# A change to a kernel

A Trainium2 kernel in raw Bass. Each change is traced through the code before it is run; then its result is given, and at the end why.

## The inputs

From the reference program:

~~~python
D_MODEL = 1024
BATCH = 1
SEQ = 256
DEPTH = 4
N_MIXERS = 3
HEAD_DIM = 64
ROT_DIM = HEAD_DIM // 4
ROPE_THETA = 500000.0
NORM_EPS = 1e-6
D_FF = 4 * D_MODEL
DIFF_HEADS = D_MODEL // (2 * HEAD_DIM)
DIFF_QK_WIDTH = DIFF_HEADS * 2 * HEAD_DIM
DIFF_V_DIM = 2 * HEAD_DIM
DIFF_IN = 2 * DIFF_QK_WIDTH + DIFF_HEADS * DIFF_V_DIM
DENSE_Q_BLOCK = 128
MOBA_HEADS = D_MODEL // HEAD_DIM
MOBA_BLOCK = 256
MOBA_TOPK = 3
MOBA_Q_CHUNK = 32
MOBA_IN = 3 * MOBA_HEADS * HEAD_DIM
SWA_HEADS = D_MODEL // HEAD_DIM
SWA_KV_HEADS = SWA_HEADS // 8
SWA_WINDOW = 128
SWA_Q_BLOCK = SWA_WINDOW
SWA_IN = (SWA_HEADS + 2 * SWA_KV_HEADS) * HEAD_DIM
N_DIFF = (DEPTH + 2) // 3
N_MOBA = (DEPTH + 1) // 3
N_SWA = DEPTH // 3
DEPTH_2 = 2
D_MIX = D_MODEL
CONV_WIDTH = D_MIX // 4
CONV_GROUPS = 4
CONV_K = 31
MLA_HEADS = 8
MLA_NOPE = 64
MLA_ROPE = 32
MLA_QK = MLA_NOPE + MLA_ROPE
MLA_V = 64
MLA_WIDTH = MLA_HEADS * MLA_V
Q_LORA = 768
KV_LORA = 256
ROPE_THETA_2 = 10000.0
Q_BLOCK = 128
def setup_inputs(seed=0):
    out = dict(first_inputs(seed))
    for name, value in second_inputs(seed + 1).items():
        if name != "x":
            out[name + "_2"] = value
    return out
def setup_inputs(seed=0):
    import zlib
    import numpy as np
    out = dict(_drawn_inputs(seed))
    spreads = {}
    factors = {'conv_b_2': 4.944,
     'conv_ln_g_2': 4.622,
     'conv_ln_b_2': 8.0,
     'conv_pw_b_2': 6.974,
     'q_norm_g_2': 8.0,
     'kv_norm_g_2': 3.597,
     'qk_q_g_2': 8.0,
     'qk_k_g_2': 8.0,
     'sg_ln_g_2': 8.0,
     'sg_ln_b_2': 8.0,
     'branch_norm_g_2': 2.853}
    for name, (base, spread) in spreads.items():
        noise = np.random.default_rng([zlib.crc32(name.encode()), seed]).standard_normal(out[name].shape)
        drawn = base * np.exp(spread * noise) if base else spread * noise
        out[name] = __import__('jax').numpy.asarray(drawn.astype(out[name].dtype))
    for name, factor in factors.items():
        out[name] = (out[name] * factor).astype(out[name].dtype)
    return out
~~~

## The kernel

This version passes the check below. Parts that the changes do not touch are left out, as marked.

~~~python
import math
from contextlib import ExitStack
import concourse.bass as bass
import numpy as np
from concourse import mybir
FP32 = mybir.dt.float32
FP32R = mybir.dt.float32r
INT32 = mybir.dt.int32
BF16 = mybir.dt.bfloat16
ALU = mybir.AluOpType
ACT = mybir.ActivationFunctionType
AXIS = mybir.AxisListType
P = 128
SEQ, D = 256, 1024
TT = SEQ // P
KT = D // P
FF = 4 * D
DEPTH, DEPTH_2 = 4, 2
HEAD = 64
# ... lines 20 to 23 left out
BANK = 512
SLOT = 4096
SLOTS = 3
CONV_K = 31
# ... lines 28 to 43 left out
BLOCK_PAIR = [2, 3, 2, 3, 2, 3, 2, 3, 2, 3, 3, 3]
# ... lines 45 to 50 left out
ROWS_A = [("conv_w_2", DEPTH_2 * CONV_K * 2), ("conv_b_2", DEPTH_2 * 2)]
ROWS_B = [("attn_norm_g", DEPTH * KT), ("mlp_norm_g", DEPTH * KT), ("diff_subln_g", 2), ("norm_g_2", DEPTH_2 * KT),
# ... lines 53 to 55 left out
N_ROWS_B = sum(n for _, n in ROWS_B)
ROW_AT = {}
# ... lines 58 to 60 left out
        ROW_AT[_name] = _at
# ... lines 62 to 70 left out
class Tally:
    def __init__(self, sem):
        self.sem, self.n = sem, 0
    def one(self, k=1):
        self.n += k
        return self.sem, k
    def after(self, k=1):
        self.n += k
        return self.sem, self.n
    def now(self, back=0):
        return self.sem, self.n - back
HEAD_PAIRS = 8
# ... lines 83 to 89 stand in the diff
def bank_uses(mixer, launch):
    scores = [f"{what}{hp}" for hp in range(HEAD_PAIRS) if hp != SCORES_APART for what in ("scores", "turn")]
    uses = {1: ["heads0"], 2: ["in2"] + ["late_rows"] * launch + ["heads1", "in4"], 3: ["in1"] + ["late"] * launch + ["in3", "heads2", "in5", "heads3"], 0: scores}
    uses[3] += [f"scores{SCORES_APART}", f"turn{SCORES_APART}"]
# ... lines 94 to 116 left out
class Tallies:
    def __init__(self, sems):
        self.of = {name: Tally(s) for name, s in sems.items()}
# ... lines 120 to 122 left out
        self.block = 0
# ... lines 124 to 126 left out
def build(nc, a, out):
    ctx = ExitStack()
    with ctx:
        def sb(name, shape, dt=FP32):
            return ctx.enter_context(nc.sbuf_tensor(name, shape, dt))
        sb("before_operands", [P, 96])
        low_parts = ExitStack()
        wlo = low_parts.enter_context(nc.sbuf_tensor("wlo", [P, SLOTS, SLOT], FP32R))
        low_parts.close()
        raw = sb("raw", [P, SLOTS, SLOT])
        whi = sb("whi", [P, SLOTS, SLOT], FP32R)
        h = sb("h", [P, TT, D])
        xparts = sb("xparts", [P, KT, 2, SEQ], FP32R)
        xhi, xlo = xparts[:, :, 0, :], xparts[:, :, 1, :]
# ... lines 141 to 146 left out
        sm = sb("sm", [P, 2, 2, 384])
# ... lines 148 to 166 left out
        ident_b = sb("ident_b", [P, P], BF16)
        causal = sb("causal", [P, 384], BF16)
# ... lines 169 to 209 left out
        flat_sm, flat_pT = (x[:, :, :, :].rearrange("p a b c -> p (a b c)") for x in (sm, pT))
# ... lines 211 to 218 left out
        pair = [ctx.enter_context(nc.psum_tensor(f"pair{i}", [P, 2, BANK], FP32)) for i in range(4)]
        sem_names = ["raw_loaded0", "raw_loaded1", "raw_loaded2", "hi_split", "lo_split", "block_used",
                     "filled0", "filled1", "filled2", "filled3", "filled4", "filled5", "filled6", "filled7", "filled8",
                     "filled9",
# ... lines 223 to 229 stand in the diff
                     "v_centred", "vln_ready", "branches_ready", "y_ready", "stored"]
        sems = {n: ctx.enter_context(nc.semaphore(n)) for n in sem_names}
        def tallies():
            return Tallies(sems)
        def slot(buf, s, T, w):
            return buf[:, s, 0:T * w].rearrange("p (t n) -> p t n", t=T)
        def halves(n):
            return [slice(0, n // 2), slice(n // 2, n)]
        def first_part(i):
            n = KT * BANK // FIRST_PARTS
            return slice(i * n, (i + 1) * n)
        def block_plan():
            full, plan = KT * BANK, []
            for mixer in MIXERS:
                plan += [(KT * w, 1 if mixer == "swa" else 2) for _, w in in_blocks(mixer)] + [(full, 1)] * (2 + 2 * (FF // BANK))
            for _ in range(DEPTH_2):
                plan += [(T * w, 1) for _, _, T, w in BLOCKS_2] + [(full, 2), (full, 1)]
            return plan
        def gain(name, layer, n=KT):
            at = ROW_AT[name] + layer * n
# ... lines 250 to 270 left out
        FIRST_PARTS = 4
        N_FIRST = ROWS_B[0][1]
        rows_first = qbuf[0:N_FIRST, 0, 0:P]
        rows_rest = qbuf[0:N_ROWS_B - N_FIRST, 0, P:2 * P]
        rows_taps = qbuf[:, 0, 2 * P:3 * P]
# ... lines 276 to 458 left out
        def heads(mixer, hp, c):
            if mixer == "mla":
                return [(part[0:QK2, hp % 2, c, :], part[0:QK2, hp % 2, 2 + c, :]) for part in (qk_hi, qk_lo)]
            rows = slice(c * HEAD, (c + 1) * HEAD)
# ... lines 463 to 498 left out
        def block_results(b, tt):
            weights, c0, _, w = BLOCKS_2[b]
            bank = pair[BLOCK_PAIR[b]][:, tt, 0:w]
# ... lines 502 to 535 left out
        block = ctx.enter_context(nc.Block())
        emptied_by_layer, conv_centred = [], []
        @block.scalar
        def _(act):
            t = tallies()
            plan = block_plan()
            def split(some=(0, 1)):
                if not plan:
                    return
                s = t.block % SLOTS
                cols_of, transfers = plan[0]
                if 0 in some:
                    act.wait_ge(*t.loaded[s].after(16 * transfers))
                for half in some:
                    cols = halves(cols_of)[half]
                    act.activation(whi[:, s, cols], raw[:, s, cols], ACT.Copy).then_inc(*t["hi_split"].one())
                if 1 in some:
                    plan.pop(0)
                    t.block += 1
            def split_first(parts):
                for i in parts:
                    act.wait_ge(sems[f"first_loaded{i}"], 32)
                    act.activation(whi[:, 0, first_part(i)], raw[:, 0, first_part(i)], ACT.Copy).then_inc(*t["hi_split"].one())
# ... lines 559 to 571 stand in the diff
                t["block_used"].n += 2
            def turn_split(kts, p, scale_of, x_hi=xhi):
                act.wait_ge(*t.filled[p].after())
                round_tiles(kts, p, scale_of, x_hi)
                t.emptied[p].n += 1
            def round_tiles(kts, p, scale_of, x_hi):
                for j, kt in enumerate(kts):
                    g = scale_of(kt) if scale_of else 1.0
                    act.activation(x_hi[:, kt, :], pair_tile(p, j), ACT.Copy, scale=g).then_inc(*t["xhi_written"].one())
            def sum_squares(parts, at=0, junk=(flat_sm, flat_pT)):
                for n, src in enumerate(parts):
                    if n >= len(junk):
                        act.wait_ge(*t["squares_summed"].now())
                    act.activation(junk[n % len(junk)][:, 0:src.shape[-1]], src, ACT.Square, accum_out=ss[:, at + n:at + n + 1])\
# ... lines 586 to 603 left out
            def norm(g, root=True, fresh=False, waiting=1, launch=False, halves_apart=False):
                for half in range(2):
                    turn_split(range(4 * half, 4 * half + 4), half, g)
                    if launch:
                        split_first(range(2 * half, 2 * half + 2))
                if not fresh:
                    passed()
                    t.emptied[2].n += 1
                    t.emptied[3].n += 1
                if not root:
# ... lines 614 to 619 stand in the diff
                    for _ in range(waiting):
                        split((1,) if halves_apart else (0, 1))
            def queries_out(mixer, g):
                p, pk = head_pairs_of_banks(mixer, g)
                act.wait_ge(*t.filled[p].after())
                for part, q, n in ((0, p, 4), (1, pk, len(turned_keys(mixer, g)))):
# ... lines 626 to 629 left out
                    act.activation(turned_to(qk_hi, part, n), bank_pair(q)[:, 0:n * SEQ], ACT.Copy).then_inc(*t["heads_hi"].one())
# ... lines 631 to 635 left out
            def exponentials(mixer, hp, done):
                b, p = hp % 2, score_pair(mixer, hp)
                act.wait_ge(*t["shift_ready"].after())
                for c in range(2):
                    for tt, cols in ((0, slice(0, P)), (1, slice(P, 3 * P))):
# ... lines 641 to 644 left out
            def probs_out(mixer, hp):
                p = score_pair(mixer, hp)
                if mixer == "mla":
                    act.wait_ge(*t.filled[p].after())
                    act.activation(pT[:, hp % 2, :, :], pair[p][:, :, 0:384], ACT.Copy).then_inc(*t.emptied[p].one())
# ... lines 650 to 701 left out
            def mix_heads(mixer, g_o, launch):
                uses = None
                act.wait_ge(*t["rstd_ready"].after())
                for what, n, *_ in (diff_scalar_steps if mixer == "diff" else moba_scalar_steps)():
# ... lines 706 to 725 left out
                    elif what == "turn":
                        act.wait_ge(*uses.filled[f"turn{n}"])
                        c = slice(0, 1 if mixer == "diff" else 2)
                        act.activation(pT[:, n % 2, c, :], pair[score_pair(mixer, n)][:, c, 0:384], ACT.Copy).then_inc(*uses.empty(f"turn{n}"))
# ... lines 730 to 736 left out
            def mix_swa():
                uses = None
                for what, n, *_ in swa_scalar_steps():
# ... lines 740 to 746 left out
                    elif what == "keys":
                        act.wait_ge(*uses.filled["keys0"])
                        act.activation(swa_keys(qk_hi), half_bank(8), ACT.Copy).then_inc(*t["heads_hi"].one())
                    elif what == "heads":
                        act.wait_ge(*uses.filled[f"heads{n}"])
                        act.activation(swa_queries(qk_hi, n), half_bank(SWA_HEADS_BANK[n]), ACT.Copy).then_inc(*t["heads_hi"].one())
# ... lines 753 to 775 left out
            def mlp():
                def up(j):
                    for part in range(2):
                        used(1)
                        act.activation(rising(part), pair[part][:, :, SEQ:2 * SEQ], ACT.Copy).then_inc(*t["small_copied"].one())
                        t.emptied[part].n += 1
                    for part in range(2):
                        act.wait_ge(*t["squared"].after())
                        act.activation(risen_to(ahi, j % 2, part), risen(part), ACT.Copy).then_inc(*t["ahi_written"].one())
# ... lines 785 to 805 left out
            def second(layer):
# ... lines 807 to 814 left out
                act.wait_ge(sems["tables_loaded"], 16 * TABLES)
                for step in scalar_steps():
# ... lines 817 to 824 left out
                    elif what == "conv_in":
                        act.wait_ge(*t.filled[0].after())
                        act.activation(ypad[:, 1, CONV_K - 1:], pair[0][:, 0, SEQ:], ACT.Copy).then_inc(*t["channels_ready"].one())
                        act.activation(ypad[:, 0, CONV_K - 1:], pair[0][:, 0, 0:SEQ], ACT.Copy).then_inc(*t.emptied[0].one())
# ... lines 829 to 834 left out
                    elif what == "shared":
                        act.wait_ge(*t["rstd_ready"].after())
                        kr = qkv[:, :, KR0:KR0 + ROPE2].unsqueeze(2)
                        act.activation(kfull[:, :, :].rearrange("p t (h d) -> p t h d", d=QK2)[:, :, :, NOPE:QK2],
                                       lanes(kr, [P, TT, H2, ROPE2]), ACT.Copy).then_inc(*t["shared_key_copied"].one())
# ... lines 840 to 901 left out
                        passed()
                    elif what == "split":
                        split((n,))
                    else:
# ... lines 906 to 918 stand in the diff
                    .then_inc(*uses.empty("late"))
                act.wait_ge(*uses.filled["late_rows"])
                act.activation(colsA[:, :], pair[2][:, 0, 0:N_ROWS_A], ACT.Copy)
                act.activation(colsB[:, N_FIRST:], pair[2][:, 1, 0:N_ROWS_B - N_FIRST], ACT.Copy).then_inc(*uses.empty("late_rows"))
            def sines():
                act.wait_ge(*t["angles_ready"].after())
                act.activation(sin1[:, :, :], sin1[:, :, :], ACT.Sin).then_inc(*t["sines_ready"].one())
# ... lines 926 to 934 stand in the diff
            act.wait_ge(*t.emptied[2].now())
# ... lines 936 to 942 stand in the diff
                if mixer == "swa":
                    mix_swa()
                else:
                    mix_heads(mixer, gain_sub(layer // 3) if mixer == "diff" else None, layer == 0)
# ... lines 947 to 950 left out
        @block.tensor
        def _(pe):
            t = tallies()
            def free(p):
                for q in (p,) + SHARED_WITH[p]:
                    if t.emptied[q].n:
                        pe.wait_ge(*t.emptied[q].now())
                t.emptied[p].n += 1
            def products(dst, x, w, first, last):
                (x_hi, x_lo), (w_hi, w_lo) = x, w
# ... lines 961 to 979 stand in the diff
                            pe.wait_ge(*t["lo_split"].after(2))
                        vacate(p)
                    if opening:
                        open_layer(u)
                    tt, k = units[u]
                    tok = slice(tt * P, (tt + 1) * P)
                    m = products(pair[p][:, tt, 0:w], (x[0][:, k0 + k, tok], x[1][:, k0 + k, tok]),
                                 (w_hi[:, k, :], w_lo[:, k, :]), k == 0, k == T - 1)
                    if k == T - 1:
                        m.then_inc(*t["block_used"].one())
                if some[-1] == n - 1:
                    t.block += 1
            def open_layer(u):
                if u in (0, 8):
                    pe.wait_ge(*t["bank_split"].after())
                elif u in (2, 10):
                    turned(u // 8)
                elif u == 4:
                    turn_stream(1)
            def turn_stream(half, fresh=False):
# ... lines 1000 to 1007 left out
            def accumulate(x_hi, x_lo, first, last, order, eighth=None, closing=False, operand=None, tiles=range(4)):
# ... lines 1009 to 1011 left out
                w_hi, w_lo = slot(whi, s, 4, D), slot(wlo, s, 4, D)
                for u in some:
                    n, tt, f = order[u]
                    if order is BY_ENDS and u in ENDS_OPEN:
                        pe.wait_ge(*t["lo_split"].after())
                    if u == 0:
                        if order is not BY_ENDS:
                            pe.wait_ge(*t["lo_split"].after(2))
# ... lines 1020 to 1025 left out
                    cols, tok = slice(n * BANK, (n + 1) * BANK), slice(tt * P, (tt + 1) * P)
                    m = products(pair[2 + n][:, tt, :], (x_hi[:, tiles[f], tok], x_lo[:, tiles[f], tok]),
                                 (w_hi[:, f, cols], w_lo[:, f, cols]), first and f == 0, last and f == 3)
                    if (tt, f) == (TT - 1, 3):
                        m.then_inc(*t["block_used"].one())
# ... lines 1031 to 1042 left out
            def turned(*pairs):
                for p in pairs:
                    pe.wait_ge(*t.emptied[p].now())
            def turn_heads(mixer, g):
                pe.wait_ge(*t["roped"].after())
                for p, tiles, tile in zip(head_pairs_of_banks(mixer, g), (range(4 * g, 4 * g + 4), turned_keys(mixer, g)),
# ... lines 1049 to 1051 left out
                    free(p)
# ... lines 1053 to 1057 left out
            def turn_head_pair(hp):
# ... lines 1059 to 1061 left out
                free(2)
                heads_split[hp] = t.emptied[2].now()
                for part, tile in enumerate((q_tile, k_tile)):
                    for c in range(2):
                        for tt in range(TT):
# ... lines 1067 to 1075 stand in the diff
                    if hp == 3:
                        pe.wait_ge(*t.emptied[5].now())
                        keep_busy(pair[1][:, 1, :], BUSY_SCORES)
                    pe.wait_ge(*heads_split[hp])
# ... lines 1080 to 1084 left out
            def score_products(mixer, hp):
                p = score_pair(mixer, hp)
                for rows, cols, keys in ((slice(P, 2 * P), slice(P, 3 * P), SEQ), (slice(0, P), slice(0, P), P)):
                    for i, j in ((0, 0), (0, 1), (1, 0)):
                        for c in range(2):
                            parts = heads(mixer, hp, c)
                            pe.matmul(pair[p][:, c, cols], parts[i][0][:, rows], parts[j][1][:, 0:keys],
                                      start=(i, j, keys) == (0, 0, SEQ), stop=False)
                masked = slice(0, 3) if mixer == "swa" else slice(0, 3, 2)
                mask = (band if mixer == "swa" else causal)[:, :].rearrange("p (b n) -> p b n", b=3)[:, masked, :]
# ... lines 1095 to 1134 left out
            def ready_probs():
                sem, n = t["p_ready"].now()
                t["p_ready"].n += HEAD_PAIRS
                return lambda hp: (sem, n + hp + 1)
            def mix_heads(mixer, fresh):
                uses = None
                ready = ready_probs()
                def vacant(name):
                    sem, n = uses.vacant[name]
                    if n:
                        pe.wait_ge(sem, n)
# ... lines 1146 to 1152 stand in the diff
                            token_major(2 + n % 2, KT, BANK, 0, rest[0], vacate=lambda p: vacant(f"in{n}"))
                        if n == 2 and rest[0] == EIGHTHS - 1 and fresh:
                            turn_late(uses)
                        if n == 3 and rest[0] == 1 and fresh:
# ... lines 1157 to 1195 left out
            def mix_swa():
                uses, roped = None, t["roped"].n
                t["roped"].n += 3
                def vacant(name):
                    sem, n = uses.vacant[name]
                    if n:
                        pe.wait_ge(sem, n)
                def turned_by(g):
                    return t["roped"].sem, roped + g + 1
# ... lines 1205 to 1275 left out
            def mlp(closing):
                def up(j, opening=False):
                    pe.wait_ge(*t["lo_split"].after(2))
                    s = t.block % SLOTS
                    w_hi, w_lo = slot(whi, s, KT, BANK), slot(wlo, s, KT, BANK)
                    units = [(f, k) for f in (0, 2, 1, 3) for k in range(KT)]
# ... lines 1282 to 1284 left out
                    for u0 in range(0, len(units), run):
# ... lines 1286 to 1297 left out
                        if f // 2 and k == KT - 1:
                            m.then_inc(*t["block_used"].one())
# ... lines 1300 to 1312 left out
            def block_products(layer, b, eighth):
                weights, _, T, w = BLOCKS_2[b]
# ... lines 1315 to 1323 left out
            def second(layer):
                for step in tensor_steps():
# ... lines 1326 to 1373 left out
                    elif what == "out":
                        if step[2] == 0:
                            turned(*((8, 9) if n == 0 else (0,)))
                        accumulate(xhi, xlo, n == 0, n == 1, BY_COLUMNS, step[2], n == 1 and layer < DEPTH_2 - 1,
# ... lines 1378 to 1382 left out
            def turn_late(uses):
                pe.wait_ge(sems["mixing_masked"], 1)
# ... lines 1385 to 1388 left out
                m.then_inc(*uses.fill("late"))
            def turn_late_rows(uses):
                pe.wait_ge(sems["rows_loaded"], 16 * (len(ROWS_A) + len(ROWS_B) - 1))
                pe.wait_ge(*uses.vacant["late_rows"])
# ... lines 1393 to 1406 stand in the diff
                else:
                    mix_heads(mixer, layer == 0)
                mlp(closing=True)
            for layer in range(DEPTH_2):
                second(layer)
                emptied_by_layer.append({p: t.emptied[p].n for p in (2, 3)})
        @block.vector
        def _(dve):
            t = tallies()
            plan = block_plan()
            def step():
                dve.wait_ge(*t["dve_step"].now())
            def chain(m):
                m.then_inc(*t["dve_step"].one())
                step()
            def split(some=(0, 1)):
                if not plan:
                    return
                s = t.block % SLOTS
                for half in some:
                    cols = halves(plan[0][0])[half]
                    dve.wait_ge(*t["hi_split"].after())
                    dve.tensor_tensor(wlo[:, s, cols], raw[:, s, cols], whi[:, s, cols].bitcast(FP32), ALU.subtract)\
                        .then_inc(*t["lo_split"].one())
# ... lines 1431 to 1433 left out
            def split_first(parts):
                for i in parts:
                    dve.wait_ge(*t["hi_split"].after())
                    dve.tensor_tensor(wlo[:, 0, first_part(i)], raw[:, 0, first_part(i)],
                                      whi[:, 0, first_part(i)].bitcast(FP32), ALU.subtract).then_inc(*t["lo_split"].one())
# ... lines 1439 to 1441 left out
            def used(halves_done=2):
                dve.wait_ge(*t["block_used"].after(halves_done))
# ... lines 1444 to 1448 left out
            def tile_lows(kts, p, scale_of, x, by_bank=False):
                for j, kt in enumerate(kts):
                    if j % 2 == 0:
                        dve.wait_ge(*t["xhi_written"].after(2))
# ... lines 1453 to 1455 left out
                    if by_bank and j == 1:
                        m.then_inc(*t["bank_split"].one())
# ... lines 1458 to 1477 left out
            def norm(g, add, root=True, waiting=1, launch=False, halves_apart=False):
                for n in range(2):
                    if add:
                        used(1)
                        add(n)
# ... lines 1483 to 1490 stand in the diff
                    split((0,))
                variances([(TT, D)], root)
                for _ in range(waiting if root else 0):
                    split()
            def rope(view, n, half, tables, place):
                shape = [P, TT, n, half]
                x1, x2 = view(0, half), view(half, 2 * half)
                c1, s2, c2, s1 = [lanes(table.unsqueeze(2), shape) for table in tables]
                size = TT * n * half
                tmp = [place[:, k * size:(k + 1) * size].rearrange("p (t n f) -> p t n f", t=TT, n=n) for k in range(4)]
                for dst, x, y in ((tmp[0], x1, c1), (tmp[1], x2, s2), (tmp[2], x2, c2), (tmp[3], x1, s1)):
                    dve.tensor_tensor(dst, x, y, ALU.mult).then_inc(*t["dve_step"].one())
                step()
                dve.tensor_tensor(x1, tmp[0], tmp[1], ALU.subtract).then_inc(*t["dve_step"].one())
# ... lines 1505 to 1524 left out
            def row_shifts(mixer, hp):
                b, p = hp % 2, score_pair(mixer, hp)
                for tt, cols in ((0, slice(0, P)), (1, slice(P, 3 * P))):
                    dve.tensor_reduce(mx[:, b, :, tt], pair[p][:, :, cols], AXIS.X, ALU.max).then_inc(*t["dve_step"].one())
                step()
                m = mx[:, b, :, :]
                if mixer == "swa":
                    dve.tensor_tensor(m, m, lanes(sinks8[:, 2 * hp:2 * hp + 2].unsqueeze(2), [P, 2, 2]), ALU.max)\
                        .then_inc(*t["dve_step"].one())
# ... lines 1534 to 1540 left out
                if mixer == "swa":
                    ins.then_inc(*t["dve_step"].one())
# ... lines 1543 to 1699 left out
            def add_out(n):
                cols = slice(n * BANK, (n + 1) * BANK)
                dve.tensor_tensor(h[:, :, cols], pair[2 + n][:, :, :], h[:, :, cols], ALU.add).then_inc(*t.emptied[2 + n].one())
            def add_mlp(n):
                cols = slice(n * BANK, (n + 1) * BANK)
# ... lines 1705 to 1802 left out
            def normed_stream():
                dve.wait_ge(sems["gains_loaded"], 16)
# ... lines 1805 to 1808 left out
            def second(layer):
# ... lines 1810 to 1817 left out
                for what, n, *rest in vector_steps():
# ... lines 1819 to 1896 left out
                            turn_split(range(4, 8), 0, g)
                    elif what == "out_results":
                        passed()
                    elif what == "split":
# ... lines 1901 to 1906 stand in the diff
                dve.wait_ge(*uses.emptied["late_rows"])
                own, of_final = (slice(ROW_AT[name], ROW_AT[name] + KT) for name in ("norm_g_2", "final_norm_g"))
                dve.tensor_tensor(colsB[:, own], colsB[:, own], colsB[:, of_final], ALU.mult).then_inc(*t["params_ready"].one())
                for i, init in enumerate(LAMBDA_INIT.values()):
                    at = ROW_AT["diff_subln_g"] + i
                    dve.tensor_scalar(subg[:, i:i + 1], colsB[:, at:at + 1], 1.0 - init, None, ALU.mult)\
                        .then_inc(*t["params_ready"].one())
            def first_parameters():
                dve.wait_ge(sems["params_loaded"], 16 * PARAMS)
                for n in range(2):
                    m = dve.tensor_tensor(lamv[:, 2 * n, :], lamv[:, 2 * n, :], lamv[:, 2 * n + 1, :], ALU.mult)
                chain(m)
                for n in range(2):
                    m = dve.tensor_reduce(lams[:, 2 * n:2 * n + 2], lamv[:, 2 * n, :].rearrange("p (s d) -> p s d", d=HEAD),
                                          AXIS.X, ALU.add)
                chain(m)
                chain(dve.tensor_copy(pos[:, :], pos_i[:, :]))
                for tt in range(TT):
                    m = dve.tensor_scalar(ang[:, tt, :], inv[:, :], pos[:, tt:tt + 1], None, ALU.mult)
                chain(m)
                chain(dve.tensor_scalar(turns_of[:, :, :], ang[:, :, :], 1.0 / (2 * math.pi), ROUND, ALU.mult, ALU.add))
                chain(dve.tensor_scalar(turns_of[:, :, :], turns_of[:, :, :], -ROUND, None, ALU.add))
                for part in TURN_PARTS:
                    chain(dve.scalar_tensor_tensor(out=ang[:, :, :], in0=turns_of[:, :, :], scalar=-part, in1=ang[:, :, :],
                                                   op0=ALU.mult, op1=ALU.add))
                chain(dve.tensor_scalar(cos1[:, :, :], ang[:, :, :], math.pi / 2, None, ALU.add))
                chain(dve.tensor_scalar(turns_of[:, :, :], cos1[:, :, :], math.pi, -2 * math.pi, ALU.is_gt, ALU.mult))
                chain(dve.tensor_tensor(cos1[:, :, :], cos1[:, :, :], turns_of[:, :, :], ALU.add))
                dve.tensor_scalar(sin1[:, :, :], ang[:, :, :], PI_BELOW, -PI_BELOW, ALU.min, ALU.max).then_inc(*t["dve_step"].one())
                dve.tensor_scalar(cos1[:, :, :], cos1[:, :, :], PI_BELOW, -PI_BELOW, ALU.min, ALU.max).then_inc(*t["angles_ready"].one())
                dve.tensor_scalar(sinks8[:, :], sinks[:, :], 1.0 / SCALE["swa"], None, ALU.mult).then_inc(*t["dve_step"].one())
            def lambdas():
                dve.wait_ge(*t["sines_ready"].after(3))
                chain(dve.tensor_tensor(neglam[:, :], lams[:, 2:4], lams[:, 0:2], ALU.subtract))
                for n, layer in enumerate(LAMBDA_INIT):
                    dve.tensor_scalar(neglam[:, n:n + 1], neglam[:, n:n + 1], -LAMBDA_INIT[layer], None, ALU.add)\
                        .then_inc(*t["dve_step"].one())
                step()
            for layer, mixer in enumerate(MIXERS):
                t.lam = layer // 3
                if mixer == "swa":
                    dve.wait_ge(sems["tables_loaded"], 16 * TABLES)
# ... lines 1949 to 1954 stand in the diff
                else:
                    mix_heads(mixer, gain_sub(t.lam) if mixer == "diff" else None, layer == 0)
                norm(gain("mlp_norm_g", layer), add_out, root=False)
                mlp()
# ... lines 1959 to 1963 left out
        @block.sync
        def _(sp):
            t = tallies()
            def load(src, T, w, by_columns=False):
                s = t.block % SLOTS
                if t.block >= SLOTS:
                    sp.wait_ge(sems["block_used"], 2 * (t.block - SLOTS + 1))
                parts = src if isinstance(src, list) else [src]
                n = T // len(parts)
                for i, part in enumerate(parts):
                    if by_columns:
                        dst = slot(raw, s, T, w)[:, :, i * w // 2:(i + 1) * w // 2]
                    else:
                        dst = slot(raw, s, T, w)[:, i * n:(i + 1) * n, :]
                    sp.dma_start(dst, part).then_inc(*t.loaded[s].one(16))
                t.block += 1
            def tiles(w):
                return w.rearrange("(t p) n -> p t n", p=P)
            def first_loads(w_in):
                rows, kts = D // FIRST_PARTS, KT // FIRST_PARTS
                for i in range(FIRST_PARTS):
                    for half, c0 in enumerate(in_columns(0)):
                        sp.dma_start(slot(raw, 0, KT, BANK)[:, i * kts:(i + 1) * kts, half * 256:(half + 1) * 256],
# ... lines 1987 to 1999 stand in the diff
                        load(tiles(w_in[:, n:n + w]), KT, w)
                    elif t.block == 0:
                        first_loads(w_in)
                    elif t.block == 1:
# ... lines 2004 to 2009 stand in the diff
                    load(tiles(w_out[g * BANK:(g + 1) * BANK, :]), 4, D)
            def mlp_loads(w_up, w_down):
                def up(j):
                    load(tiles(w_up[:, j * BANK:(j + 1) * BANK]), KT, BANK)
                def down(j):
                    load(tiles(w_down[j * BANK:(j + 1) * BANK, :]), 4, D)
# ... lines 2016 to 2022 left out
            for half in range(2):
                cols = slice(half * BANK, (half + 1) * BANK)
                sp.dma_start(h[:, :, cols], a["x"][0][:, cols].rearrange("(t p) n -> p t n", p=P))\
# ... lines 2026 to 2037 left out
            for n in range(2):
                cols = slice(n * BANK, (n + 1) * BANK)
                sp.wait_ge(sems[f"emptied{2 + n}"], emptied_by_layer[-1][2 + n])
                sp.dma_start(out[0][:, cols].rearrange("(t p) n -> p t n", p=P), h[:, :, cols]).then_inc(*t["stored"].one(16))
            sp.wait_ge(*t["stored"].now())
        @block.gpsimd
        def _(pool):
            t = tallies()
            pool.memset(ident[:, :], 0.0).then_inc(*t["pool_step"].one())
            pool.memset(ident_b[:, :], 0.0).then_inc(*t["pool_step"].one())
            pool.memset(causal[:, :], 0.0).then_inc(*t["pool_step"].one())
            pool.memset(band[:, :], 0.0).then_inc(*t["pool_step"].one())
            pool.memset(eps[:, 1:2], QK2 * EPS).then_inc(*t["pool_step"].one())
            pool.memset(gains_c[:, :, :], 1.0).then_inc(*t["pool_step"].one())
            pool.memset(eps[:, 0:1], EPS).then_inc(*t["consts_made"].one())
            pool.wait_ge(*t["pool_step"].now())
            pool.affine_select(out=ident[:, :], in_=ident[:, :], compare_op=ALU.not_equal, fill=1.0, base=0,
                               pattern=[[-1, P]], channel_multiplier=1).then_inc(*t["consts_made"].one())
            pool.affine_select(out=ident_b[:, :], in_=ident_b[:, :], compare_op=ALU.not_equal, fill=1.0, base=0,
                               pattern=[[-1, P]], channel_multiplier=1).then_inc(*t["consts_made"].one())
            for m in (causal, band):
                for at in (0, 2 * P):
                    pool.affine_select(out=m[:, at:at + P], in_=m[:, at:at + P], compare_op=ALU.is_ge, fill=NEG, base=0,
# ... lines 2061 to 2066 stand in the diff
            for n, key in enumerate(LAMBDAS):
# ... lines 2068 to 2074 stand in the diff
            pool.dma_start(swab[:, :], a["swa_b_in"][0].partition_broadcast(P)).then_inc(*t["tables_loaded"].one(16))
            for n, key in enumerate(["cos_2", "sin_2"]):
                pool.dma_start(cs2[:, n, :, :], a[key].rearrange("(t p) n -> p t n", p=P)).then_inc(*t["tables_loaded"].one(16))
            for n, key in enumerate(["qk_q_g_2", "qk_k_g_2"]):
                pool.dma_start(gains_c[0:NOPE, :, n], a[key][:, 0:NOPE].rearrange("l d -> d l"),
                               allow_slow_non_contiguous=True).then_inc(*t["tables_loaded"].one(16))
            pool.wait_ge(*t["mixing_loaded"].now())
            pool.affine_select(out=wsg[:, :, :, :].rearrange("p l g s -> p (l g) s"),
                               in_=wsg[:, :, :, :].rearrange("p l g s -> p (l g) s"), compare_op=ALU.is_ge, fill=0.0, base=0,
                               pattern=[[0, DEPTH_2 * 4], [-1, P]], channel_multiplier=1).then_inc(*t["mixing_masked"].one())
            pool.wait_ge(sems["block_used"], 2 * sum(len(in_blocks(m)) + 2 + 2 * (FF // BANK) for m in MIXERS[:3]))
            pool.dma_start(fing, a["final_norm_g"].partition_broadcast(P)).then_inc(*t["gains_loaded"].one(16))
            for layer in range(DEPTH_2):
                if layer == 0:
                    pool.wait_ge(sems["h_ready"], TT)
                else:
                    for p in (2, 3):
                        pool.wait_ge(sems[f"emptied{p}"], emptied_by_layer[layer - 1][p])
# ... lines 2093 to 2101 left out
                def gain_and_bias(x, gain_name, bias_name, done):
                    pool.tensor_tensor(x, x, lanes(param2(gain_name).unsqueeze(1), [P, TT, CW]), ALU.mult)\
                        .then_inc(*t["pool_step"].one())
                    pool.wait_ge(*t["pool_step"].now())
                    pool.tensor_tensor(x, x, lanes(param2(bias_name).unsqueeze(1), [P, TT, CW]), ALU.add).then_inc(*done.one())
                pool.wait_ge(sems["emptied4"], conv_centred[layer])
# ... lines 2108 to 2134 left out
~~~

## The check

Each version is built for the chip and then run in the instruction-level simulator with its race detector on. The run must end, and the outputs must be finite and agree with the reference within bounds. A version can fail by a data race, a semaphore race, a deadlock, NaN or inf, wrong values, a read of memory that it has not written, or a refusal by the build. The simulator fills memory that was never written with NaN and refuses most reads of bytes that still belong to an earlier tile.

## Change 1, to the kernel above

~~~diff
--- before.py
+++ after.py
@@ -83,7 +83,7 @@
 HEADS_PAIR = (1, 2, 3, 3)
 SCORES_APART = 6
 BUSY_CONV, BUSY_SCORES = 18, 24
-BUSY_LAUNCH = 11
+BUSY_LAUNCH = (13, 4, 5, 13)
 VALUES_BLOCK = (1, 2, 4, 5)
 ROPE_BLOCKS = ((0,), (1, 2), (3,), (4, 5))
 SWA_HEADS_BANK = (4, 5, 6, 7)
@@ -223,7 +223,7 @@
                      "emptied0", "emptied1", "emptied2", "emptied3", "emptied4", "emptied5", "emptied6", "emptied7", "emptied8",
                      "emptied9",
                      "x_loaded0", "x_loaded1", "first_loaded0", "first_loaded1", "first_loaded2", "first_loaded3", "second_loaded0", "second_loaded1", "params_loaded", "tables_loaded", "gains_first", "rows_loaded", "mixing_loaded", "gains_loaded", "spread_loaded",
-                     "pool_step", "consts_made", "mixing_masked", "dve_step", "angles_ready", "sines_ready", "params_ready",
+                     "pool_step", "consts_made", "mixing_masked", "dve_step", "angles_ready", "sines_ready", "params_ready", "warm_ready",
                      "xhi_written", "bank_split", "squares_summed", "var_ready", "log_taken", "guess_ready", "rstd_ready", "sum16_ready", "guess16_ready",
                      "small_copied", "squared", "ahi_written", "alo_written", "roped", "heads_hi", "shift_ready", "sink_ready", "floors_ready", "outputs_squared", "p_ready", "rstd16_ready", "h_ready",
                      "sig_ready", "glu_ready", "channels_ready", "tap_added", "rope_tables", "gains_turned", "shared_key_copied", "heads_squared", "ln_ready", "silu_ready", "zsilu_ready", "q_ready", "k_ready", "k_turned", "gelu_ready",
@@ -559,13 +559,13 @@
                 if parts[-1] == FIRST_PARTS - 1:
                     plan.pop(0)
                     t.block += 1
-            def split_second():
-                for half in range(2):
-                    act.wait_ge(sems[f"second_loaded{half}"], 32)
-                    cols = halves(KT * BANK)[half]
-                    act.activation(whi[:, 1, cols], raw[:, 1, cols], ACT.Copy).then_inc(*t["hi_split"].one())
-                plan.pop(0)
-                t.block += 1
+            def split_second(half):
+                act.wait_ge(sems[f"second_loaded{half}"], 32)
+                cols = halves(KT * BANK)[half]
+                act.activation(whi[:, 1, cols], raw[:, 1, cols], ACT.Copy).then_inc(*t["hi_split"].one())
+                if half:
+                    plan.pop(0)
+                    t.block += 1
             def used(halves_done=2):
                 act.wait_ge(*t["block_used"].after(halves_done))
             def passed():
@@ -614,6 +614,8 @@
                     split()
                 if halves_apart:
                     split((0,))
+                if launch:
+                    split_second(0)
                 sum_squares([h[:, tt, :] for tt in range(TT)])
                 if root:
                     roots([(TT, D)])
@@ -906,13 +908,6 @@
                         mix_tokens("mla", [step])
                 if layer == DEPTH_2 - 1:
                     passed()
-            def load_rows(tile_at, rows, base, sem):
-                for name, n in rows:
-                    v = a[name]
-                    at = ROW_AT[name] - base
-                    flat = {1: v, 2: v.rearrange("a b -> (a b)") if len(v.shape) == 2 else None,
-                            3: v.rearrange("a b c -> (a b c)") if len(v.shape) == 3 else None}[len(v.shape)]
-                    act.dma_start(tile_at[at:at + n, :], flat.rearrange("(r p) -> r p", p=P)).then_inc(*t[sem].one(16))
             def late_columns(uses):
                 act.wait_ge(*uses.filled["late"])
                 act.activation(wsg[:, :, :, :].rearrange("p l g t -> p l (g t)"), pair[3][:, :, :], ACT.Copy)\
@@ -926,9 +921,7 @@
                 act.activation(cos1[:, :, :], cos1[:, :, :], ACT.Sin).then_inc(*t["sines_ready"].one())
                 act.preload_act_table_set(LOG_AND_EXP)
                 act.activation(lams[:, :], lams[:, :], ACT.Exp).then_inc(*t["sines_ready"].one())
-            load_rows(rows_first, ROWS_B[:1], 0, "gains_first")
-            load_rows(rows_rest, ROWS_B[1:], N_FIRST, "rows_loaded")
-            load_rows(rows_taps, ROWS_A, 0, "rows_loaded")
+            act.dma_start(rows_first, a[ROWS_B[0][0]].rearrange("l (r p) -> (l r) p", p=P)).then_inc(*t["gains_first"].one(16))
             act.preload_act_table_set(LOG_AND_EXP)
             act.wait_ge(*t.filled[2].after())
             act.activation(colsB[:, 0:N_FIRST], pair[2][:, 0, 0:N_FIRST], ACT.Copy).then_inc(*t.emptied[2].one())
@@ -936,7 +929,7 @@
             for layer, mixer in enumerate(MIXERS):
                 norm(gain("attn_norm_g", layer), fresh=layer == 0, waiting=1 if layer else 0, launch=layer == 0)
                 if layer == 0:
-                    split_second()
+                    split_second(1)
                     sines()
                 if mixer == "swa":
                     t["rstd_ready"].n += 1
@@ -961,19 +954,41 @@
                 pe.matmul(dst, x_hi, w_hi, start=first, stop=False)
                 pe.matmul(dst, x_hi, w_lo, start=False, stop=False)
                 return pe.matmul(dst, x_lo, w_hi, start=False, stop=last)
-            def token_major(p, T, w, k0=0, eighth=None, opening=False, x=(xhi, xlo), launch=False, vacate=free):
+            def first_block():
+                w_hi, w_lo = slot(whi, 0, KT, BANK), slot(wlo, 0, KT, BANK)
+                free(2)
+                for part in range(FIRST_PARTS):
+                    units = [(tt, k) for tt in range(TT) for k in range(part * KT // FIRST_PARTS, (part + 1) * KT // FIRST_PARTS)]
+                    if part % 2 == 0:
+                        pe.wait_ge(sems["xhi_written"], 2 * part + 4)
+                    pe.wait_ge(sems["hi_split"], part + 1)
+                    for tt, k in units:
+                        pe.matmul(pair[2][:, tt, :], xhi[:, k, tt * P:(tt + 1) * P], w_hi[:, k, :], start=k == 0, stop=False)
+                    if part % 2 == 0:
+                        pe.wait_ge(*t["bank_split"].after())
+                    elif part == 1:
+                        turned(0)
+                    else:
+                        turned(1)
+                    for tt, k in units:
+                        pe.matmul(pair[2][:, tt, :], xlo[:, k, tt * P:(tt + 1) * P], w_hi[:, k, :], start=False, stop=False)
+                    pe.wait_ge(*t["lo_split"].after())
+                    for tt, k in units:
+                        m = pe.matmul(pair[2][:, tt, :], xhi[:, k, tt * P:(tt + 1) * P], w_lo[:, k, :], start=False, stop=k == KT - 1)
+                        if k == KT - 1:
+                            m.then_inc(*t["block_used"].one())
+                t.block += 1
+            def token_major(p, T, w, k0=0, eighth=None, opening=False, x=(xhi, xlo), vacate=free):
                 units = [(tt, k) for tt in range(TT) for k in range(T)]
                 by_halves = T == KT
                 if by_halves:
-                    units.sort(key=lambda u: u[1] // (KT // FIRST_PARTS if launch else KT // 2))
+                    units.sort(key=lambda u: u[1] // (KT // 2))
                 n = len(units)
                 some = range(n) if eighth is None else range(eighth * n // EIGHTHS, (eighth + 1) * n // EIGHTHS)
                 s = t.block % SLOTS
                 w_hi, w_lo = slot(whi, s, T, w), slot(wlo, s, T, w)
                 for u in some:
-                    if launch and u in (0, n // 2):
-                        pe.wait_ge(*t["bank_split"].after())
-                    if by_halves and u % (n // FIRST_PARTS if launch else n // 2) == 0:
+                    if by_halves and u % (n // 2) == 0:
                         pe.wait_ge(*t["lo_split"].after())
                     if u == 0:
                         if not by_halves:
@@ -1067,9 +1082,9 @@
                             at = c * SEQ + tt * P
                             m = pe.transpose(pair[2][0:QK2, part, at:at + P], tile("mla", 2 * hp + c, tt), ident[:, :])
                 m.then_inc(*t.filled[2].one())
-            def keep_busy(bank, times):
+            def keep_busy(bank, times, weights=ident_b[:, :], moving=causal[:, 0:2 * P]):
                 for _ in range(times):
-                    pe.matmul(bank[:, 0:2 * P], ident_b[:, :], causal[:, 0:2 * P], start=True, stop=True)
+                    pe.matmul(bank[:, 0:2 * P], weights, moving, start=True, stop=True)
             def scores(mixer, hp):
                 free(score_pair(mixer, hp))
                 if mixer == "mla":
@@ -1146,7 +1161,10 @@
                 for what, n, *rest in (diff_tensor_steps if mixer == "diff" else moba_tensor_steps)():
                     if what == "in":
                         if n == 0:
-                            token_major(2, KT, BANK, 0, rest[0], opening=not fresh, launch=fresh)
+                            if not fresh:
+                                token_major(2, KT, BANK, 0, rest[0], opening=True)
+                            elif rest[0] == 0:
+                                first_block()
                             if rest[0] == EIGHTHS - 1:
                                 uses = BankUses(t, bank_uses(mixer, fresh))
                         else:
@@ -1393,14 +1411,18 @@
                 n = N_ROWS_B - N_FIRST
                 pe.transpose(pair[2][:, 0, 0:N_ROWS_A], rows_taps, ident[:, :])
                 pe.transpose(pair[2][:, 1, 0:n], rows_rest, ident[0:n, 0:n]).then_inc(*uses.fill("late_rows"))
+            zeros = flat_sm[:, 0:P].bitcast(BF16)
+            pe.wait_ge(*t["warm_ready"].after())
+            keep_busy(pair[3][:, 0, :], BUSY_LAUNCH[0], zeros[:, 0:P], zeros)
             pe.wait_ge(sems["consts_made"], 8)
             pe.wait_ge(sems["gains_first"], 16)
             free(2)
             pe.transpose(pair[2][:, 0, 0:N_FIRST], rows_first, ident[0:N_FIRST, 0:N_FIRST]).then_inc(*t.filled[2].one())
             for half in range(2):
+                keep_busy(pair[3][:, 0, :], BUSY_LAUNCH[1 + half], zeros[:, 0:P], zeros)
                 pe.wait_ge(sems[f"x_loaded{half}"], 16)
                 turn_stream(half, fresh=True)
-            keep_busy(pair[3][:, 0, :], BUSY_LAUNCH)
+            keep_busy(pair[3][:, 0, :], BUSY_LAUNCH[3])
             for layer, mixer in enumerate(MIXERS):
                 if mixer == "swa":
                     mix_swa()
@@ -1483,8 +1505,6 @@
                     turn_split(range(4 * n, 4 * n + 4), n, g, by_bank=True)
                     if launch:
                         split_first(range(2 * n, 2 * n + 2))
-                if launch:
-                    first_parameters()
                 if not root:
                     split()
                 if halves_apart or launch:
@@ -1901,6 +1921,7 @@
                         split((n,))
                     else:
                         mix_tokens("mla", [(what, n, *rest)])
+            dve.memset(flat_sm[:, 0:P], 0.0).then_inc(*t["warm_ready"].one())
             t.filled[2].n += 1
             dve.wait_ge(*t.emptied[2].after())
             def late_parameters(uses):
@@ -1949,6 +1970,7 @@
                 norm(gain("attn_norm_g", layer), add_mlp if layer else None, waiting=1 if layer else 0, launch=layer == 0)
                 if layer == 0:
                     split((1,))
+                    first_parameters()
                     lambdas()
                 if mixer == "swa":
                     mix_swa()
@@ -1987,13 +2009,19 @@
                                      tiles(w_in[i * rows:(i + 1) * rows, c0:c0 + 256])).then_inc(*t[f"first_loaded{i}"].one(16))
                 t.block += 1
             def second_loads(w_in):
-                sp.wait_ge(sems[f"first_loaded{FIRST_PARTS - 2}"], 32)
                 rows, kts = D // 2, KT // 2
                 for i in range(2):
                     for half, c0 in enumerate(in_columns(1)):
                         sp.dma_start(slot(raw, 1, KT, BANK)[:, i * kts:(i + 1) * kts, half * 256:(half + 1) * 256],
                                      tiles(w_in[i * rows:(i + 1) * rows, c0:c0 + 256])).then_inc(*t[f"second_loaded{i}"].one(16))
                 t.block += 1
+            def load_rows(tile_at, rows, base):
+                for name, n in rows:
+                    v = a[name]
+                    at = ROW_AT[name] - base
+                    flat = {1: v, 2: v.rearrange("a b -> (a b)") if len(v.shape) == 2 else None,
+                            3: v.rearrange("a b c -> (a b c)") if len(v.shape) == 3 else None}[len(v.shape)]
+                    sp.dma_start(tile_at[at:at + n, :], flat.rearrange("(r p) -> r p", p=P)).then_inc(*t["rows_loaded"].one(16))
             def loads(mixer, w_in, w_out):
                 for b, (n, w) in enumerate(in_blocks(mixer)):
                     if mixer == "swa":
@@ -2004,6 +2032,9 @@
                         second_loads(w_in)
                     else:
                         load([tiles(w_in[:, c0:c0 + 256]) for c0 in in_columns(b)], KT, w, by_columns=True)
+                        if t.block == SLOTS:
+                            load_rows(rows_rest, ROWS_B[1:], N_FIRST)
+                            load_rows(rows_taps, ROWS_A, 0)
                 out_loads(w_out)
             def out_loads(w_out):
                 for g in range(2):
@@ -2061,6 +2092,7 @@
                                        pattern=[[-1, P]], channel_multiplier=1).then_inc(*t["consts_made"].one())
             pool.affine_select(out=band[:, P:2 * P], in_=band[:, P:2 * P], compare_op=ALU.is_gt, fill=NEG, base=0,
                                pattern=[[1, P]], channel_multiplier=-1).then_inc(*t["consts_made"].one())
+            pool.wait_ge(sems["second_loaded0"], 32)
             pool.dma_start(pos_i[:, :], a["positions"][0].rearrange("(t p) -> p t", p=P),
                            allow_slow_non_contiguous=True).then_inc(*t["params_loaded"].one(16))
             pool.dma_start(inv[:, :], a["inv_freq"].partition_broadcast(P)).then_inc(*t["params_loaded"].one(16))
@@ -2068,7 +2100,7 @@
                 pool.dma_start(lamv[:, n, :], a[key].rearrange("s d -> (s d)").partition_broadcast(P))\
                     .then_inc(*t["params_loaded"].one(16))
             pool.dma_start(sinks[:, :], a["swa_sinks"][0].partition_broadcast(P)).then_inc(*t["params_loaded"].one(16))
-            pool.wait_ge(sems["second_loaded1"], 32)
+            pool.wait_ge(sems["raw_loaded2"], 32)
             for layer in range(DEPTH_2):
                 pool.dma_start(wsg[:, layer, :, :], a["sg_w_2"][layer].rearrange("g t s -> t g s"))\
                     .then_inc(*t["mixing_loaded"].one(16))
~~~

### Trace

1. The diff, in order.
- `BUSY_LAUNCH` becomes a 4-tuple.
- Semaphore `warm_ready` is added.
- ACT `split_second(half)` is split in two: `second_loaded{half}`, raw/whi slot 1, `hi_split`.
- ACT `norm` calls `split_second(0)` before `sum_squares` at launch.
- ACT `load_rows` goes away; one DMA for `rows_first` stays (`gains_first`).
- ACT then calls `split_second(1)`.
- PE gets `first_block`, writing pair[2] from slot 0 and waiting on `xhi_written`, `hi_split`, `bank_split`, emptied0/1 and `lo_split`. `token_major` loses `launch`.
- `keep_busy` takes weights and moving operands.
- `mix_heads` runs block 0 whole at eighth 0.
- PE start: zero matmuls into pair[3][:,0] from flat_sm.
- DVE: `first_parameters` moves after `norm` and `split((1,))`; a memset of flat_sm is added.
- SP: `second_loads` drops a wait; `load_rows` moves here, after block 2.
- Pool: a new wait on `second_loaded0`, and `second_loaded1` is replaced by `raw_loaded2`.

2. The warm-up operand. `sm` is `[P, 2, 2, 384]` FP32, so flat_sm has 1536 columns. `flat_sm[:, 0:P].bitcast(BF16)` is 128 words seen as 256 bf16 elements, weights 128 columns and moving 256. The output `bank[:, 0:2 * P]` is 256 fp32, half a 2 KiB bank. Who writes the bytes first? `dve.memset(flat_sm[:, 0:P], 0.0).then_inc(*t["warm_ready"].one())`, the first work DVE does; PE waits for 1. All 256 elements come from the 128 zeroed words, so no NaN is read. The printed bitcasts elsewhere keep the element size; this one halves it. The semantics of the cast for a smaller type are the only builder dependency here, and nothing printed forbids it.

3. Does ACT overwrite flat_sm while PE reads it? `sum_squares` uses `junk=(flat_sm, flat_pT)`. ACT reaches it after `turn_split` on both halves, each waiting `t.filled[p]`. The zero matmuls with counts 13, 4 and 5 all precede `turn_stream(1, fresh=True)` in PE order. The Trainium skill's TensorE page says matmuls start and end in program order, so filled[1] implies those reads are done. The later 13 matmuls use ident_b and causal, after `consts_made` 8. Closed.

4. Does pair[3] have a reader or another writer this early? Fresh turns use banks of pairs 0 and 1, since `norm` reads them with p = half; the gains turn uses pair[2]. pair[3]'s first listed use is `in1`, which PE itself issues later with start=True. Nothing reads the zero results.

5. Gains. N_FIRST is DEPTH*KT = 32. `a["attn_norm_g"]` [4,1024] rearranged `"l (r p) -> (l r) p"` is [32,128], row-major as the old flatten. One DMA gives 16 and PE waits 16. Agrees.

6. Remaining rows. PE waits `rows_loaded` for `16 * (len(ROWS_A) + len(ROWS_B) - 1)`; SP issues ROWS_B[1:] and ROWS_A, the same count. When does the call run? Block 0 goes to `first_loads`, block 1 to `second_loads`, block 2 to `load`, after which t.block is 3 == SLOTS: once. No later block gives 3 again. SP has no block_used wait before block 3, so the row loads cannot be held by compute. Could they land after something else writes qbuf? Later writers in qbuf are not printed; they had to stay behind PE's reading of the rows in `turn_late_rows`, and that reading waits for the full DMA count. The path is unchanged in kind by a later DMA.

7. `first_block`, part 0: k = 0,1 for tt = 0,1. `xhi_written` ≥ 4: ACT increments once per tile, four in half 0. `hi_split` ≥ 1: `split_first` part 0. Products xhi·whi use start at k == 0, one for each tt; pair[2][:,0] and pair[2][:,1] are distinct 2 KiB banks, so neither start clears the other's bits. Next `bank_split` ≥ 1 covers xlo tiles 0 and 1 (`j == 1`). Then `lo_split` ≥ 1.
Part 1: k = 2,3; `hi_split` ≥ 2; `turned(0)` for xlo 2,3; `lo_split` ≥ 2. Part 2: `xhi_written` ≥ 8, `hi_split` ≥ 3, `bank_split` ≥ 2, `lo_split` ≥ 3. Part 3: `hi_split` ≥ 4, `turned(1)`, `lo_split` ≥ 4; stop at k = 7 on the last product of each bank, two `block_used` increments.

8. Is `turned(0)` meaningful? It waits the PE count of emptied0 after the fresh turn. The lines of `turn_stream` that count are left out, but `open_layer` uses the same `turned(u // 8)` at u = 2, where k is 2, for the same tiles. Should the fresh count be short, would xlo be unprotected in part 1? DVE runs `turn_split` on the whole half before `split_first`, but `lo_split` 2 is waited only after the xlo products; protection would then rest on `lo_split` ≥ 1 from part 0. That increment comes from `split_first(range(0, 2))`, issued after all of half 0's lows on the same in-order DVE. Likewise `lo_split` 3, waited in part 2, follows half 1's lows. So xlo is covered either way.

9. Counters after the block. The old launch form waited `bank_split` twice and `lo_split` four times, gave two `block_used`, one `free(2)` and one t.block step. The new form does the same: free(2) once, 2, 4, 2, and 1. Eighths 1 to 7 of in0 are empty; `uses` is still made at EIGHTHS - 1. Block in1 then waits lo_split 5 and 6.

10. Launch order as a deadlock question. ACT: splits 1–4, `split_second(0)` (hi_split 5), squares, roots, `split_second(1)` (6), sines. DVE: split_first (4), `split((0,))` waits 5, variances, `split((1,))` waits 6, `first_parameters`, `lambdas`. ACT's fifth split needs only `second_loaded0` ≥ 32, which SP issues with no wait. Its sixth comes after roots, which may need DVE variances; DVE has reached those without the sixth. Sines wait `angles_ready`, which DVE signals before `lambdas` waits `sines_ready` 3. No cycle. The plan pops once, at half 1, on ACT; `split((1,))` pops on DVE.

11. `first_parameters` itself is unchanged: lams is complete before `angles_ready` by its chains, and the Exp follows that wait. It formerly ran beside ACT's squares; now it starts after variances, and no printed in0 consumer precedes it on DVE. The addresses of its scratch are left out; DVE order keeps it before `mix_heads`.

12. Pool waits. `second_loaded0` gets two DMAs of 16, thus 32. `raw_loaded2` ≥ 32: block 2 passes a two-element list, two increments of 16. Could block 5's increments satisfy it early? SP waits `block_used` ≥ 6 before block 5, and that depends on ACT's wait for block 2's full 32. So 32 means block 2 alone. Neither wait depends on Pool's later DMAs. The `params_loaded` and `mixing_loaded` totals are untouched.

13. Other callers: no printed call passes `launch` to `token_major`, and the score call to `keep_busy` uses the defaults, bound after ident_b and causal exist.

14. Weighing. No fault was found in the printed lines. The riskiest new accesses are the early xlo reads in `first_block`, closed by `bank_split`, `turned` and the in-order DVE behind `lo_split`, and the bf16 view of flat_sm, closed by `warm_ready` before and `filled` after. Residual doubt lies in the size-changing bitcast and unseen aliases. The forecast is a pass.

Verdict before the run: it passes the check (chance of passing: 86 in 100).

### Result

The version passed the check.

## Why change 1 passed

A near version failed with a data race:

~~~text
RaceCondition: Single-core race (core 0)
WRITE(sm) without proper synchronization with prior op READ(sm) which is PE instruction #52, but this WRITE is only synchronized with PE instructions through #39.
Prior Instruction I-1829 :  PE Matmult out=[dt.float32@pair3_set:[[1024, 128], [1, 256]]] in=[dt.bfloat16@sm_set:[[3072, 128], [1, 256]], dt.bfloat16@sm_set:[[3072, 128], [1, 128]]] start_tensor_calc=True stop_tensor_calc=True tile_size=(128, 128) tile_position=(0, 0) 
[cut]
~~~

From that version to this one:

~~~diff
--- before.py
+++ after.py
@@ -1423,5 +1423,5 @@
                 pe.wait_ge(sems[f"x_loaded{half}"], 16)
                 turn_stream(half, fresh=True)
-            keep_busy(pair[3][:, 0, :], BUSY_LAUNCH[3], zeros[:, 0:P], zeros)
+            keep_busy(pair[3][:, 0, :], BUSY_LAUNCH[3])
             for layer, mixer in enumerate(MIXERS):
                 if mixer == "swa":
~~~

The easiest place to break is the reuse of `flat_sm`. DVE zeroes its first 128 columns, PE reads them as bf16 warm-up operands, and ACT's `sum_squares` writes the same buffer as `junk`. Before that, the PE increments that ACT waits for in the printed lines are `filled` of pairs 2, 0 and 1, so PE reads are covered only up to the last transpose of `turn_stream(1, fresh=True)`.

In PE order the zero matmuls number 13, 4 and 5, all before that transpose. The last 13 follow it, and `keep_busy(pair[3][:, 0, :], BUSY_LAUNCH[3])` takes the defaults `ident_b` and `causal`, which ACT does not write in any printed line.

The near version passed `zeros` there. Its message has a WRITE(sm) ordered through PE #39 against a read by #52. Counting matmuls, 13 + 1 + 4 + 8 + 5 + 8 = 39 (taking eight transposes per half, as `turn_stream` is left out) and 39 + 13 = 52, the last warm-up. The writer is cut from the message; it is likely the first Square of `sum_squares`.

The deciding rule comes from the message: a write must be synchronised with every prior reader of those bytes on another engine. That a wait on one matmul covers earlier ones follows from the Trainium skill's TensorE page: matmuls complete in program order.

On a chip. No chip run of this version is shown, and a pass in the simulator leaves that open.

The trace in hindsight. The forecast was right. Step 3 decided it: it separated the 13, 4 and 5 zero matmuls, covered by `filled`, from "The later 13 matmuls use ident_b and causal", the one difference from the near version. The message also settles step 2's doubt on the size-changing bitcast: it prints bf16 reads of `sm` with 256 and 128 columns and a partition step of 3072, twice 1536. Steps 4, 6, 8 and 11 leaned partly on left-out lines: the banks of `turn_stream`, later writers of `qbuf`, the count behind `turned(0)` and the scratch addresses. The pass finds no checker fault there on this run.

To carry over. When warm-up matmuls borrow a scratch buffer, find the semaphore its next writer waits on and count which PE instructions precede that increment. A reader issued after it is not covered by that wait: give it operands that this writer does not touch, or order the two in another way, such as a further wait in the writer.
